# A change to a kernel

A Trainium2 kernel in raw Bass. Each change is traced through the code before it is run; then its result is given, and at the end why.

## The inputs

From the reference program:

~~~python
D_MODEL = 1024
BATCH = 1
SEQ = 256
DEPTH = 4
N_MIXERS = 3
N_MLA_LAYERS = (DEPTH + 2) // 3
N_SWA_LAYERS = (DEPTH + 1) // 3
N_FOX_LAYERS = DEPTH // 3
BLOCK = 128
NEG_INF = -1e30
RMS_EPS = 1e-6
LN_EPS = 1e-5
DEEPNORM_ALPHA = (2 * DEPTH) ** 0.25
DEEPNORM_BETA = (8 * DEPTH) ** -0.25
MLA_HEADS = 16
MLA_NOPE_DIM = 64
MLA_ROPE_DIM = 32
MLA_V_DIM = 64
MLA_Q_RANK = 384
MLA_KV_RANK = 256
ROPE_THETA = 10000.0
MLA_WIDTH = MLA_HEADS * MLA_V_DIM
MLA_IN = MLA_Q_RANK + MLA_KV_RANK + MLA_ROPE_DIM + MLA_WIDTH
SWA_Q_HEADS = 16
SWA_KV_HEADS = 4
SWA_GROUP = SWA_Q_HEADS // SWA_KV_HEADS
SWA_HEAD_DIM = 64
WINDOW = 128
SWA_WIDTH = SWA_Q_HEADS * SWA_HEAD_DIM
SWA_KV_WIDTH = SWA_KV_HEADS * SWA_HEAD_DIM
SWA_IN = 2 * SWA_WIDTH + 2 * SWA_KV_WIDTH
FOX_HEADS = 16
FOX_HEAD_DIM = 64
FOX_WIDTH = FOX_HEADS * FOX_HEAD_DIM
FOX_IN = 4 * FOX_WIDTH + FOX_HEADS
DEPTH_2 = 1
POOL_WINDOWS = (2, 4, 8, 16)
POOL_GROUPS = len(POOL_WINDOWS)
POOL_WIDTH = D_MODEL // 2
EPS = 1e-6
def setup_inputs(seed=0):
    out = dict(first_inputs(seed))
    for name, value in second_inputs(seed + 1).items():
        if name != "x":
            out[name + "_2"] = value
    return out
def setup_inputs(seed=0):
    import zlib
    import numpy as np
    out = dict(_drawn_inputs(seed))
    spreads = {}
    factors = {'mla_q_norm': 8.0,
     'mla_kv_norm': 8.0,
     'swa_sinks': 8.0,
     'b_ada_2': 4.449,
     'norm_mix_g_2': 8.0,
     'pool_scale_2': 3.227,
     'norm_ffn_g_2': 23.878,
     'norm_final_g_2': 7.813}
    for name, (base, spread) in spreads.items():
        noise = np.random.default_rng([zlib.crc32(name.encode()), seed]).standard_normal(out[name].shape)
        drawn = base * np.exp(spread * noise) if base else spread * noise
        out[name] = jnp.asarray(drawn.astype(out[name].dtype))
    for name, factor in factors.items():
        out[name] = (out[name] * factor).astype(out[name].dtype)
    return out
~~~

## The kernel

This version passes the check below. Parts that the changes do not touch are left out, as marked.

~~~python
import concourse.bass as bass
import numpy as np
from concourse import mybir
from contextlib import ExitStack
F32 = mybir.dt.float32
F32R = mybir.dt.float32r
U32 = mybir.dt.uint32
BF16 = mybir.dt.bfloat16
ALU = mybir.AluOpType
ACT = mybir.ActivationFunctionType
AX = mybir.AxisListType
P = 128
S = 256
B = S // P
D = 1024
KD = D // P
DEPTH = 4
ALPHA = float((2 * DEPTH) ** 0.25)
# ... lines 19 to 21 left out
HEADS = 16
HD = 64
Q_RANK, KV_RANK, ROPE = 384, 256, 32
MLA_DK = HD + ROPE
MLA_IN = Q_RANK + KV_RANK + ROPE + D
LATENT = Q_RANK + KV_RANK
MLA_GATE = LATENT + ROPE
# ... lines 29 to 31 left out
MOBA_HEADS = 8
# ... lines 33 to 35 left out
PG = len(POOL_WINDOWS)
# ... lines 37 to 41 left out
COLS = 512
CK = 4
CHUNK = CK * COLS
PIECE = CHUNK // 2
PACE = 15
PK = CK // 2
RAW = 2
RING = 4
# ... lines 50 to 55 stand in the diff
ARENA = NKEYS * S
X_TOK = 22528
REST = X_TOK + B * D
KEPT = [("ident", P), ("iota", NKEYS), ("zeros", P)]
# ... lines 60 to 100 left out
class Unit:
    def __init__(self, plan, kind, dst, how, ktiles=KD, cols=COLS, pieces=0, k0=0, col0=0, tiles=4, width=P, pair=None, at=0,
                 block=None, after=()):
        self.kind, self.dst, self.how = kind, dst, how
        self.ktiles, self.cols, self.pieces, self.k0, self.col0 = ktiles, cols, pieces, k0, col0
        self.tiles, self.width = tiles, width
        self.n = len(plan)
        self.at, self.block = at, block
        projected = [u.pair for u in plan if u.pair < PAIRS]
        self.pair = pair if pair is not None else PAIRS - 1 - projected[-1] if projected else 0
        same = [u for u in plan if u.pair == self.pair]
        self.before = after[0] if after else same[-1] if same else None
        last = plan[-1].count if plan else {"act": 0, "dve": 0}
        self.count = dict(last)
        self.pieces_done = (plan[-1].pieces_done if plan else 0) + pieces
        self.fulls = (plan[-1].fulls if plan else 0) + (pieces == 0)
        self.part_count = []
        for engine, _ in how:
            engines = ("act", "dve") if engine == "both" else (engine,)
            for e in engines:
                self.count[e] += 1
            self.part_count.append({e: self.count[e] for e in engines})
# ... lines 123 to 129 stand in the diff
          pool_w_in, pool_scale_in, aug_in, keys_in, x_spill, mod_rows, out):
    n_chunks = stream.shape[0]
    with ExitStack() as ctx:
        def sb(name, shape, dt=F32):
            return ctx.enter_context(nc.sbuf_tensor(name, shape, dt))
        def sem(name):
            return ctx.enter_context(nc.semaphore(name))
        raw = sb("raw", [P, RAW, CHUNK])
        w_hi = sb("w_hi", [P, RING, PIECE], F32R)
        w_lo = sb("w_lo", [P, RING, PIECE], F32R)
        xT_hi = sb("xT_hi", [P, KD, S], F32R)
        xT_lo = sb("xT_lo", [P, KD, S], F32R)
        arena = sb("arena", [P, ARENA])
# ... lines 143 to 159 left out
        banks = ctx.enter_context(nc.psum_tensor("banks", [P, 8, COLS], F32))
        def const(name):
            names = [n for n, _ in TABLES]
            a = sum(n for _, n in TABLES[:names.index(name)])
            n = dict(TABLES)[name]
            if a < KEPT_W:
                return kept[:, a:a + n]
            return arena[:, REST + a - KEPT_W:REST + a - KEPT_W + n]
        def cut(at, *dims):
            n = int(np.prod(dims))
            v = arena[:, at:at + n]
            if len(dims) == 1:
                return v
            names = "abc"[:len(dims)]
            spec = {names[k]: dims[k] for k in range(1, len(dims))}
            return v.rearrange(f"p ({' '.join(names)}) -> p {' '.join(names)}", **spec)
        def bank_of(unit, part):
            return banks[:, 2 * unit.pair + unit.at + part, :]
        def third_bank(L):
            return 2 * L["late"][1].pair + 1
        def score_bank(h, third):
            if third is None or h < 4:
                return banks[:, 4 + h % 2]
            return banks[:, (4, third, 5)[(h - 4) % 3]]
        ident = const("ident")
# ... lines 185 to 192 stand in the diff
        forget_mask = cut(11264, HEADS, 3, P)
        slope_mask = cut(11264, HEADS, 3 * P)
        forget = cut(10240, 3, S)[0:HEADS]
        ada_sum = [cut(21824, COLS), cut(32256, COLS), cut(26624, COLS)]
        moba = dict(mod=cut(0, 6, D), h=cut(6144, B, D), u=cut(8192, B, AW), q=cut(9216, B, AW), k=cut(10240, B, AW),
                    v=cut(11264, B, AW), gates=cut(12288, B, 2 * D), qT=cut(16384, 4, S), kT=cut(17408, 4, S),
                    o=cut(18432, B, AW), diffT=cut(20480, PG, S), m=cut(6144, B, D), pw=cut(26112, PG, P),
                    tmp=cut(27136, 4, MOBA_HEADS, 8), ps=cut(27392, PG),
# ... lines 201 to 224 left out
        plan = []
        def turn_units(dstT, tiles, width=P, how=COPY2, t_at=0):
            found = []
            for t0 in range(0, tiles, 4):
                n = min(4, tiles - t0)
                cuts = [(t_at + t0, t_at + t0 + min(n, 2))] + ([(t_at + t0 + 2, t_at + t0 + n)] if n > 2 else [])
                dst = [cut if dstT is None else dstT[0:width, cut[0]:cut[1]] for cut in cuts]
                found.append(Unit(plan, "turn", dst, how[:len(dst)], col0=t0, tiles=n, width=width))
            return found
        def split_turn_units(tiles, t_at=0):
            return turn_units(None, tiles, how=SPLIT2, t_at=t_at)
# ... lines 236 to 245 stand in the diff
            first = Unit(plan, "token", [x_tok[:, b, 0:COLS] for b in range(B)], [("dve", how)] * B, pieces=4)
            last = Unit(plan, "token", [x_tok[:, 0, COLS:D]], [("dve", how)], col0=COLS)
            other = Unit(plan, "token", [x_tok[:, 1, COLS:D]], [("dve", how)], col0=COLS, pieces=4, pair=last.pair, at=1,
                         after=(last.before,))
            return [first, last, other]
        def block_turn_units(closing, blocks=range(B), earlier=()):
            found = []
            for b in blocks:
                for half in range(2):
                    after = (earlier[half],) if earlier else (closing[0],) if closing else (None,)
                    found.append(Unit(plan, "turn", [(4 * half, 4 * half + 4, b)], [("both", "split")], col0=4 * half,
                                      pair=closing[0].pair if closing else b, at=half, block=b, after=after))
# ... lines 258 to 261 left out
        layers = []
        for l in range(DEPTH):
            kind = ("mla", "swa", "fox")[l % 3]
            L = dict(kind=kind, l=l)
            if l == 0:
                L["xT"] = block_turn_units(None)
            else:
                L["xT"] = layers[-1]["next"]
# ... lines 270 to 279 stand in the diff
            elif kind == "swa":
                L["gate"] = token_units(attn["gate"], D, SILU2)
                L["kv"] = [Unit(plan, "mixed", [attn["kT"][:, 0:2], attn["v"][:, :, 0:256]], COPY2, pieces=4)]
                L["q"] = feature_units(attn["qT"], KD, [("act", "scaled"), ("dve", "scaled")])
# ... lines 284 to 332 left out
        kept_loaded = sem("kept_loaded")
        x_loaded = [sem(f"x_loaded{b}") for b in range(B)]
        tables_loaded, ln_loaded, norm_loaded = sem("tables_loaded"), sem("ln_loaded"), sem("norm_loaded")
        spilled, keys_loaded, end_loaded = sem("spilled"), sem("keys_loaded"), sem("end_loaded")
        piece_hi, piece_lo, hidden_hi, hidden_lo = sem("piece_hi"), sem("piece_lo"), sem("hidden_hi"), sem("hidden_lo")
        fox_loaded, moba_loaded, g2_loaded = sem("fox_loaded"), sem("moba_loaded"), sem("g2_loaded")
        piece_landed = [sem(f"piece_landed{s}") for s in range(RAW * CK // PK)]
        piece_used, unit_full = sem("piece_used"), sem("unit_full")
        evac_act, evac_dve = sem("evac_act"), sem("evac_dve")
        x_ready, x_half, h_half = sem("x_ready"), sem("x_half"), sem("h_half")
        ln_used = sem("ln_used")
        dve_order, act_order = sem("dve_order"), sem("act_order")
# ... lines 345 to 351 stand in the diff
        out_full, out_taken, gated_heads = sem("out_full"), sem("out_taken"), sem("gated_heads")
        f_abs, f_exp, f_ready = sem("f_abs"), sem("f_exp"), sem("f_ready")
        f_stored, f_spread, f_masked = sem("f_stored"), sem("f_spread"), sem("f_masked")
        c_loaded, mod_stored, mod_loaded = sem("c_loaded"), sem("mod_stored"), sem("mod_loaded")
        bada_loaded, sum_cleared, ada_used = sem("bada_loaded"), sem("sum_cleared"), sem("ada_used")
        ada_summed = sem("ada_summed")
        c_silu, h_ready, merged_ready = sem("c_silu"), sem("h_ready"), sem("merged_ready")
        eps_ready = sem("eps_ready")
        shifted_ready, exp_ready, pick_ready = sem("shifted_ready"), sem("exp_ready"), sem("pick_ready")
        a_taken = sem("a_taken")
        wf_split = sem("wf_split")
        key_matched = sem("key_matched")
        hot_ready, g_full, g_taken = sem("hot_ready"), sem("g_full"), sem("g_taken")
        rms_ready, half_ready, root_ready, gained = sem("rms_ready"), sem("half_ready"), sem("root_ready"), sem("gained")
        stored = sem("stored")
        first_block, end_ready = sem("first_block"), sem("end_ready")
        evac_sem = {"act": evac_act, "dve": evac_dve}
        def wait_full(eng, unit):
            if unit.pieces:
                eng.wait_ge(piece_used, unit.pieces_done)
            else:
                eng.wait_ge(unit_full, unit.fulls)
        def wait_put(eng, units):
            for e in ("act", "dve"):
                counts = [part[e] for u in units for part in u.part_count if e in part]
                if counts:
                    eng.wait_ge(evac_sem[e], max(counts))
        def half_raw(s):
            return raw[:, s // 2, (s % 2) * PIECE:(s % 2 + 1) * PIECE]
        part_of_piece = []
        for unit in plan:
            for n in range(unit.pieces):
                if unit.kind in ("token", "feature", "mixed") and unit.ktiles > PK * n:
                    part_of_piece.append((min(PK, unit.ktiles - PK * n), unit.cols))
                else:
                    part_of_piece.append((PK, COLS))
        def used(view, piece):
            ktiles, cols = part_of_piece[piece]
# ... lines 390 to 395 stand in the diff
        n_pieces = 2 * (n_chunks - DEPTH * ADA_CHUNKS)
        FIRST_U = n_pieces - 2 * NKEYS
        FIRST_V = n_pieces - NKEYS
        HALF = NKEYS // 2
        PICK_EXP, PICK_TURNED = 13, 14
        @block.sync
        def _(sp):
            sp.dma_start(x_tok[:, 0], x_in[0:P, :]).then_inc(x_loaded[0], 16)
            split, summed, at = 0, 0, 0
            freed = []
            for L in layers:
# ... lines 407 to 411 left out
                at = out_chunks[-1] + 1
# ... lines 413 to 429 left out
            for n in (0, 1, 2, 3, 4, 5, 8, 9, 10, 11, 12, 13, 14, 15, 6, 7):
                for half in range(2):
                    sp.wait_ge(*freed[-2 * RAW])
                    s = len(freed) % (2 * RAW)
                    sp.dma_start(half_raw(s), stream[at + n][:, half * PIECE:(half + 1) * PIECE]).then_inc(piece_landed[s], 16)
# ... lines 435 to 437 left out
            with sp.Fori(at // RAW, n_chunks // RAW) as turn:
                for s in range(RAW):
                    for half in range(2):
                        sp.wait_ge(piece_lo, 2 * RAW * turn - 2 * RAW + 2 * s + half + 1 - 2 * DEPTH * ADA_CHUNKS)
                        sp.dma_start(half_raw(2 * s + half), stream[RAW * turn + s][:, half * PIECE:(half + 1) * PIECE]).then_inc(
# ... lines 443 to 449 left out
        def _(pool):
            def load(dst, src, signal):
                pool.dma_start(dst, src).then_inc(signal, 16)
# ... lines 453 to 456 left out
            def gate_heads(l):
# ... lines 458 to 464 left out
                if L["kind"] == "swa":
                    for taken, lo, hi in SWA_GROUPS:
                        pool.wait_ge(out_taken, HEADS * l + taken)
                        for b in range(B):
                            mine, by = (x[:, b, HD * (lo // 8 * 8):HD * (lo // 8 * 8 + 8)].rearrange("p (a n) -> p a n", a=2)[
                                :, :, HD * (lo % 8):HD * (lo % 8 + hi - lo)] for x in (o, gate))
                            ins = pool.tensor_tensor(mine, mine, by, ALU.mult)
                        ins.then_inc(gated_heads, 1)
                else:
                    for lo, hi in GATE_GROUPS:
                        pool.wait_ge(out_taken, HEADS * l + hi)
                        mine = o[:, :, lo * HD:hi * HD]
# ... lines 477 to 487 stand in the diff
                pool.tensor_tensor(tmp[1], x2, sin, ALU.mult)
                pool.tensor_tensor(tmp[2], x2, cos, ALU.mult)
                pool.tensor_tensor(tmp[3], x1, sin, ALU.mult).then_inc(queries_turned, 1)
                pool.wait_ge(queries_turned, turned[0] + 1)
                pool.tensor_tensor(x1, tmp[0], tmp[1], ALU.subtract)
                pool.tensor_tensor(x2, tmp[2], tmp[3], ALU.add).then_inc(queries_turned, 1)
                turned[0] += 2
                pool.wait_ge(queries_turned, turned[0])
# ... lines 496 to 501 left out
            for l in range(DEPTH):
# ... lines 503 to 509 left out
                if layers[l]["kind"] == "swa":
                    wait_full(pool, layers[l - 1]["oT"][1])
                    pool.wait_ge(tables_loaded, 16)
                    for h in range(HEADS):
                        slope = float(2.0 ** (-8.0 * (h + 1) / HEADS))
                        pool.tensor_scalar(slope_mask[:, h], const("dist"), -slope, None, ALU.mult).then_inc(slopes_ready, 1)
                if layers[l]["kind"] == "fox":
                    sums = x_spill[0:2].rearrange("a b n -> (a b n)")
                    pool.wait_ge(f_ready, 1)
                    pool.dma_start(sums.rearrange("(h t) -> h t", t=S), forget[:, 0]).then_inc(f_stored, 16)
                    pool.wait_ge(f_stored, 16)
                    spread = sums.rearrange("(h t) -> h t", t=S).partition_broadcast(P)
                    for part, block in ((1, 0), (2, 1)):
# ... lines 523 to 532 stand in the diff
                    load(moba["mod"][:, 0:3].rearrange("p a n -> p (a n)"), rows(mod_rows[0, 0:3 * D]), mod_loaded)
                    load(gain, rows(g2_in[0]), g2_loaded)
                    load(moba["pw"], pool_w_in, moba_loaded)
                    load(moba["ps"], pool_scale_in, moba_loaded)
                for i in range(ADA_UNITS):
                    n = ADA_UNITS * l + i
                    wait_put(pool, [layers[l]["ada"][i // 2]])
# ... lines 540 to 561 left out
        def _(pe):
            piece = [0]
            def bank_free(unit):
                if unit.before is not None and unit.pair < PAIRS:
                    wait_put(pe, [unit.before])
            def take_piece(ahead=0):
                pe.wait_ge(piece_lo, piece[0] + ahead + 1)
# ... lines 569 to 573 left out
            def parts_product(out, stationary, moving, first, last, **k):
                pe.matmul(out, stationary[0], moving[0], start=first, stop=False, **k)
                pe.matmul(out, stationary[0], moving[1], start=False, stop=False, **k)
                return pe.matmul(out, stationary[1], moving[0], start=False, stop=last, **k)
            def project(unit, late=()):
                bank_free(unit)
                two = [bank_of(unit, 0), bank_of(unit, 1)]
                k = 0
                for _ in range(unit.pieces):
# ... lines 583 to 585 left out
                    for kt in range(min(PK, unit.ktiles - k)):
                        first, last = k == 0, k == unit.ktiles - 1
                        a = unit.k0 + k
                        if unit.kind == "token":
# ... lines 590 to 595 stand in the diff
                                                   [x[:, kt, t * P:(t + 1) * P] for x in w], [xT_hi[:, a], xT_lo[:, a]],
                                                   first and t % 2 == 0, last, skip_group_check=True)
                        else:
                            for t in range(2):
# ... lines 600 to 607 left out
            def block_products(unit, block, bank, w, k, kt):
                first, last = k == 0, k == KD - 1
                x = [part[:, k, block * P:(block + 1) * P] for part in (xT_hi, xT_lo)]
                return parts_product(bank[:, 0:unit.cols], x, [part[:, kt, 0:unit.cols] for part in w], first, last,
                                     skip_group_check=True)
# ... lines 613 to 636 left out
            def turn(unit, src):
                bank_free(unit)
                if unit.block is not None:
                    for t in range(unit.tiles):
                        c = (unit.col0 + t) * P
                        mm = pe.transpose(bank_of(unit, 0)[:, t * P:(t + 1) * P], src[:, unit.block, c:c + P], ident)
                    mm.then_inc(unit_full, 1)
                    return
                for t in range(unit.tiles):
                    for b in range(B):
                        c = (unit.col0 + t) * unit.width
                        mm = pe.transpose(bank_of(unit, t // 2)[0:unit.width, (t % 2) * S + b * P:(t % 2) * S + (b + 1) * P],
                                          src[:, b, c:c + unit.width], ident)
                mm.then_inc(unit_full, 1)
# ... lines 651 to 721 left out
            def attention(heads, q, k, v, ada=(), late=(), beside=(), gated=None, third=None):
                g0 = heads_done[0]
                late_pair[0] = late
                def turn_probs(h):
                    g = g0 + h
                    pe.wait_ge(probs_ready, g + 1)
                    if g >= 2:
                        pe.wait_ge(out_taken, g - 1)
                    for c in range(3):
                        mm = pe.transpose(banks[:, 6 + g % 2, c * P:(c + 1) * P], probs[:, g % 2, c * P:(c + 1) * P], ident)
                    mm.then_inc(probsT_full, 1)
                def outputs(h):
                    g = g0 + h
                    pe.wait_ge(probsT_ready, g + 1)
                    o = banks[:, 6 + g % 2, 3 * P:3 * P + 2 * HD]
                    pt = probsT[:, g % 2]
                    pe.matmul(o[:, 0:HD], pt[:, 0:P], v(h, 0), start=True, stop=True, skip_group_check=True)
                    pe.matmul(o[:, HD:2 * HD], pt[:, P:2 * P], v(h, 0), start=False, stop=False, skip_group_check=True)
                    pe.matmul(o[:, HD:2 * HD], pt[:, 2 * P:3 * P], v(h, 1), start=False, stop=True,
                              skip_group_check=True).then_inc(out_full, 1)
                for i in range(heads + 2):
                    if i == 0 and i in ada:
                        wait_put(pe, late[:1])
                        ada_chunk(0)
                    if beside and i == 2:
                        wait_put(pe, late)
                    if third is not None and i >= 3:
                        if i % 2 and i + 1 < heads:
                            pair_scores(i + 1, q, k, third)
                    elif i != 1 and max(i + 1, 2) < heads:
                        scores(max(i + 1, 2), q, k)
                    if i and i in ada:
                        wait_put(pe, late)
                        ada_chunk(ada.index(i))
                    if 1 <= i <= heads:
                        turn_probs(i - 1)
                    if i == heads + 1 and gated is not None:
                        turn_gated(gated[0], 0, gated[1])
                    if i >= 2:
                        outputs(i - 2)
                    if 0 <= i - 2 < 4 * len(beside):
                        project_half(beside[(i - 2) // 4], (i - 2) % 4)
                heads_done[0] += heads
            def open_layer(unit, turned, ready, count, src, between=None):
                def turn_block(b):
                    for half in range(2):
                        pe.wait_ge(ready, count + 2 * b + half + 1)
# ... lines 769 to 781 left out
            for L in layers:
# ... lines 783 to 787 left out
                    open_first(opening, L["xT"])
                if L["kind"] == "mla":
                    for u in L["w_in"][1:]:
                        project(u)
# ... lines 792 to 817 stand in the diff
                    for u in L["gate"][1:] + L["kv"] + L["q"][:1]:
                        project(u)
                    wait_put(pe, L["kv"] + L["q"][:1])
                    def half(h):
                        return HD * (h // SWA_GROUP % 2)
                    def queries(n):
                        h = SWA_ORDER[n]
                        return attn["qT"][half(h):half(h) + HD, h // 8 * 4 + h % 4]
                    def keys(n):
# ... lines 827 to 836 left out
                else:
# ... lines 838 to 849 left out
                    queries = lambda h: attn["qT"][HD * (h % 2):HD * (h % 2 + 1), h // 2]
                    keys = lambda h: attn["kT"][HD * (h % 2):HD * (h % 2 + 1), h // 2]
# ... lines 852 to 859 left out
                project_closing(L["out"][1:])
            open_layer(M["u"][0], M["hT"], h_half, 0, moba["h"], lambda: ada_rows(DEPTH - 1))
            for u in M["q"] + M["k"] + M["gates"][:2]:
                project(u)
# ... lines 864 to 870 stand in the diff
            bank_free(unit)
            pe.wait_ge(moba_loaded, 48)
            wait_put(pe, M["u"])
            for g in range(PG):
# ... lines 875 to 880 left out
            wait_put(pe, M["qT"] + M["kT"])
            queries = lambda h: moba["qT"][HD * (h % 2):HD * (h % 2 + 1), h // 2]
            keys = lambda h: moba["kT"][HD * (h % 2):HD * (h % 2 + 1), h // 2]
# ... lines 884 to 988 left out
        def _(act):
            order = [0]
            def link(ins):
                order[0] += 1
# ... lines 993 to 1008 stand in the diff
                evacuate_only(unit)
                split_ahead(unit.pieces_done)
            def evacuate_only(unit):
                for part, (engine, how) in enumerate(unit.how):
                    if engine == "dve":
                        continue
                    wait_full(act, unit)
                    dst = unit.dst[part]
# ... lines 1017 to 1026 stand in the diff
                        for t in range(2):
                            ins = act.activation(xT_hi[:, dst[0] + t], bank_of(unit, part)[:, t * S:(t + 1) * S], ACT.Copy,
                                                 scale=moba["ps"][:, dst[0] + t:dst[0] + t + 1])
                        ins.then_inc(evac_act, 1)
                        continue
                    n = int(np.prod(dst.shape[1:]))
                    src = bank_of(unit, part)[0:dst.shape[0], 0:n]
                    if len(dst.shape) == 3:
                        src = src.rearrange("p (a n) -> p a n", a=dst.shape[1])
                    if how == "scaled":
                        act.activation(dst, src, ACT.Copy, scale=HD ** -0.5).then_inc(evac_act, 1)
                        continue
                    fn = {"copy": ACT.Copy, "split": ACT.Copy, "silu": ACT.Silu, "sigmoid": ACT.Sigmoid}[how]
                    act.activation(dst, src, fn).then_inc(evac_act, 1)
            heads_done = [0]
            def attention(heads, kind, last=None, mix=None, beside=()):
                g0 = heads_done[0]
                before = beside[0].pieces_done - beside[0].pieces if beside else 0
                for i in range(heads + 1):
                    if i < heads:
                        g = g0 + i
                        act.wait_ge(max_ready, g + 1)
                        if g >= 2:
                            act.wait_ge(probsT_full, g - 1)
                        if g >= 4:
                            act.wait_ge(out_taken, g - 3)
                        if kind == "swa":
                            act.activation(sink_exp[:, g % 4], neg_max[:, g % 4], ACT.Exp, bias=sink[:, SWA_ORDER[i]:SWA_ORDER[i] + 1])
                        for b, (lo, hi) in enumerate(((0, P), (P, 3 * P))):
                            ins = act.activation(probs[:, g % 2, lo:hi], s_sb[:, g % 2, lo:hi], ACT.Exp, scale=-1.0,
                                                 bias=neg_max[:, g % 4, b:b + 1], accum_out=row_sum[:, g % 4, b:b + 1])
                        ins.then_inc(probs_ready, 1)
                    if i == 1 and last is not None:
                        evacuate_only(last)
                    if i == 1 and mix is not None:
                        evacuate_only(mix)
                        split_ahead(mix.pieces_done)
                    if i >= 1:
                        g = g0 + i - 1
                        act.wait_ge(probsT_full, g + 1)
                        if g >= 2:
                            act.wait_ge(out_full, g - 1)
                        act.activation(probsT[:, g % 2], banks[:, 6 + g % 2, 0:384], ACT.Copy).then_inc(probsT_ready, 1)
                    if i == 2 and last is not None and not beside:
                        split_ahead(last.pieces_done)
                    if beside and i >= 4 and i % 2 == 0:
                        split_ahead(before + i // 2 - 1)
                heads_done[0] += heads
# ... lines 1075 to 1088 left out
            for L in layers:
# ... lines 1090 to 1097 left out
                if L["kind"] == "mla":
                    for u in L["w_in"][0:2]:
                        evacuate(u)
                    wait_put(act, L["w_in"][0:2])
                    for b in range(B):
                        for a, (lo, hi) in enumerate(((0, Q_RANK), (Q_RANK, LATENT))):
                            link(act.activation(mla["o"][:, b, 0:hi - lo], mla["h"][:, b, lo:hi], ACT.Square,
                                                accum_out=small[:, 8 + 2 * a + b:9 + 2 * a + b]))
                    link(act.activation(small[:, 12:14], small[:, 8:10], ACT.Sqrt, bias=small[:, 5:6], scale=1.0 / Q_RANK))
                    act.activation(small[:, 14:16], small[:, 10:12], ACT.Sqrt, bias=small[:, 5:6],
# ... lines 1108 to 1114 stand in the diff
                    for b, u in enumerate(L["q_up"][1:]):
# ... lines 1116 to 1131 stand in the diff
                    for u in L["gate"] + L["kv"] + L["q"][:1]:
                        evacuate(u)
                    split_ahead(L["late"][1].pieces_done - 1)
                else:
# ... lines 1136 to 1249 left out
            act.activation(y_end[:, 0], y_end[:, 0], ACT.Copy, scale=small[:, 2:3]).then_inc(rms_ready, 1)
            act.wait_ge(root_ready, 2)
            act.wait_ge(gained, 2)
            act.activation(y_end[:, 1, 0:COLS], y_end[:, 1, 0:COLS], ACT.Copy, scale=small[:, 3:4]).then_inc(half_ready, 1)
        @block.vector
        def _(dve):
            order = [0]
            def link(ins):
                order[0] += 1
                ins.then_inc(dve_order, 1)
                dve.wait_ge(dve_order, order[0])
            def note(ins):
                order[0] += 1
                ins.then_inc(dve_order, 1)
# ... lines 1264 to 1275 stand in the diff
                    split_next()
            def evacuate(unit):
                split_ahead(unit.pieces_done - 1)
                evacuate_only(unit)
                split_ahead(unit.pieces_done)
            def evacuate_only(unit):
                for part, (engine, how) in enumerate(unit.how):
# ... lines 1283 to 1285 left out
                    dst = unit.dst[part]
                    bank = bank_of(unit, part)
                    if engine == "both":
                        dve.wait_ge(evac_act, unit.part_count[part]["act"])
                        lo, hi = dst[0:2]
                        n = P if len(dst) == 3 else S
                        block = slice(dst[2] * P, (dst[2] + 1) * P) if len(dst) == 3 else slice(0, S)
                        if how == "split":
                            ins = dve.tensor_tensor(xT_lo[:, lo:hi, block], bank[:, 0:(hi - lo) * n].rearrange("p (a n) -> p a n", a=hi - lo),
                                                    xT_hi[:, lo:hi, block].bitcast(F32), ALU.subtract)
                        else:
                            dve.wait_ge(moba_loaded, 48)
                            for t in range(2):
                                ins = dve.scalar_tensor_tensor(out=xT_lo[:, lo + t], in0=bank[:, t * S:(t + 1) * S],
# ... lines 1300 to 1310 stand in the diff
                    if len(dst.shape) == 3:
                        src = src.rearrange("p (a n) -> p a n", a=dst.shape[1])
                    if how == "copy":
                        ins = dve.tensor_copy(dst, src)
                    elif how == "three_parts":
# ... lines 1316 to 1318 left out
                        ins = dve.tensor_tensor(picked[:, 4], g_rest, picked[:, 3], ALU.subtract)
                    elif how == "scaled":
                        ins = dve.tensor_scalar(dst, src, HD ** -0.5, None, ALU.mult)
                    elif how == "residual":
                        ins = dve.scalar_tensor_tensor(out=dst, in0=dst, scalar=ALPHA, in1=src, op0=ALU.mult, op1=ALU.add)
                    elif how == "add_bias":
                        ins = dve.tensor_scalar(dst, src, bf[:, 0:1], None, ALU.add)
# ... lines 1326 to 1328 left out
                    elif how == "gate_attn":
                        dve.wait_ge(evac_dve, unit.part_count[part]["dve"] - 1)
# ... lines 1331 to 1333 left out
                    elif how == "gate1":
                        dve.wait_ge(evac_dve, unit.part_count[part]["dve"] - 1)
                        link(dve.tensor_tensor(gated[:, 0], src, moba["mod"][:, 2, unit.col0:unit.col0 + COLS], ALU.mult))
                        ins = dve.tensor_tensor(dst, dst, gated[:, 0], ALU.add)
                    ins.then_inc(evac_dve, 1)
# ... lines 1339 to 1495 left out
            for L in layers:
# ... lines 1497 to 1507 left out
                if L["kind"] == "mla":
# ... lines 1509 to 1521 left out
                    for b in range(B):
                        kr = mla["h"][:, b, LATENT:MLA_GATE]
                        rotate(kr[:, 0:16], kr[:, 16:32], const("mcos")[:, 16 * b:16 * b + 16], const("msin")[:, 16 * b:16 * b + 16],
                               [mla["tmp"][:, t, 0] for t in range(4)], None)
                    dve.sem_inc(k_roped, 1)
                    evacuate(L["w_in"][2])
# ... lines 1528 to 1541 stand in the diff
                    attention(HEADS, "mla", float(MLA_DK ** -0.5), mla["o"], l, queries_left)
                elif L["kind"] == "swa":
                    for u in L["gate"]:
                        evacuate(u)
# ... lines 1546 to 1812 left out
    def product(w, tiles=KD, cols=None):
# ... lines 1814 to 1884 left out
~~~

## The check

Each version is built for the chip and then run in the instruction-level simulator with its race detector on. The run must end, and the outputs must be finite and agree with the reference within bounds. A version can fail by a data race, a semaphore race, a deadlock, NaN or inf, wrong values, a read of memory that it has not written, or a refusal by the build. The simulator fills memory that was never written with NaN and refuses most reads of bytes that still belong to an earlier tile. The race detector takes semaphore waits and drains, with what follows from them, as order. Queue order serves between TensorE's matmuls and transposes, except in the row-tile case below; on another engine it does not order a compute instruction's write after an earlier compute instruction's read, whatever the distance. It also counts as data races, when nothing orders them, two engines on one PSUM bank and 32-partition quadrant, reads included; two matmuls from different row tiles of one tiling mode into one bank and quadrant; and two Pool instructions in which different Q7 cores both read or both write the same 16 partitions, the cores being counted from each operand's start partition. A wait on an engine's compute instruction covers its earlier compute instructions. Most reads of SBUF or PSUM bytes last written under another tensor's name are refused, padding included.

## Change 1, to the kernel above

~~~diff
--- before.py
+++ after.py
@@ -50,6 +50,7 @@
 PAIRS = 2
 ADA_UNITS = 6 * D // COLS // DEPTH
 CHUNK_ORDER = dict(swa=((6, 10), (4, 6), (0, 4)), fox=((8, 10), (0, 8), (12, 16), (10, 12)))
+ROPE_GROUPS = tuple((-(-n * COLS // MLA_DK), -(-(n + 1) * COLS // MLA_DK)) for n in range(3))
 GATE_GROUPS = ((0, 4), (4, 8), (8, 12), (12, 15), (15, 16))
 SWA_ORDER = (0, 4, 1, 5, 2, 6, 3, 7, 8, 12, 9, 13, 10, 14, 11, 15)
 SWA_GROUPS = ((4, 0, 2), (8, 2, 4), (12, 8, 10), (14, 10, 11), (16, 11, 12))
@@ -123,7 +124,7 @@
         plan.append(self)
 COPY2 = [("act", "copy"), ("dve", "copy")]
 SILU2 = [("act", "silu"), ("act", "silu")]
-HEADS2 = [("act", "keys_values"), ("dve", "keys_values")]
+KEYS_VALUES = [("act", "keys"), ("dve", "copy")]
 SPLIT2 = [("both", "split"), ("both", "split")]
 SIGM2 = [("act", "sigmoid"), ("act", "sigmoid")]
 def build(nc, x_in, stream, table_in, bands_in, ln_in, mla_norm_in, sinks_in, wf_in, bf_in, c_in, bada_in, g2_in,
@@ -185,8 +186,8 @@
         x_tok = cut(X_TOK, B, D)
         ln_gb = cut(28928, 2, D)
         gain = cut(31232, D)
-        mla = dict(h=cut(0, B, MLA_IN), q=cut(3392, B, HEADS * MLA_DK), kv=cut(6464, B, HEADS * 2 * HD),
-                   k=cut(10560, B, HEADS * MLA_DK), qT=cut(13632, HEADS, S), kT=cut(17728, HEADS, S),
+        mla = dict(h=cut(0, B, MLA_IN), q=cut(3392, B, HEADS * MLA_DK), v=cut(6464, B, D), krT=cut(8512, 1, S),
+                   qT=cut(13632, HEADS, S), kT=cut(17728, HEADS, S),
                    o=cut(10560, B, D), tmp=cut(27200, 4, HEADS, 16), g=cut(28224, LATENT))
         attn = dict(qT=cut(0, KD, S), kT=cut(2048, KD, S), v=cut(4096, B, D), gate=cut(6144, B, D),
                     o=cut(8192, B, D))
@@ -236,10 +237,6 @@
         def token_units(dst, width, how=COPY2, pieces=4, at=None, **k):
             return [Unit(plan, "token", [dst[:, b, c:min(c + COLS, width)] for b in range(B)], how,
                          cols=min(COLS, width - c), pieces=pieces, **k) for c in (range(0, width, COLS) if at is None else at)]
-        def heads_of(b, lo, hi):
-            k = mla["k"][:, b].rearrange("p (h d) -> p h d", d=MLA_DK)[:, lo:hi, 0:HD]
-            v = mla["kv"][:, b].rearrange("p (h d) -> p h d", d=2 * HD)[:, lo:hi, HD:]
-            return k, v
         def feature_units(dst, tiles, how=COPY2):
             return [Unit(plan, "feature", [dst[:, t:t + 2], dst[:, t + 2:t + 4]], how, pieces=4) for t in range(0, tiles, 4)]
         def closing_units(how):
@@ -270,10 +267,11 @@
             if kind == "mla":
                 L["w_in"] = token_units(mla["h"], MLA_IN)
                 L["cT"] = split_turn_units(5)
+                L["krT"] = [Unit(plan, "turn", [mla["krT"][0:ROPE, 0:1]], [("act", "copy")], tiles=1, width=ROPE, pair=L["cT"][1].pair,
+                                 at=1, after=(L["cT"][1].before,))]
                 L["q_up"] = token_units(mla["q"], HEADS * MLA_DK, ktiles=3, pieces=2)
-                L["kv_up"] = [Unit(plan, "token", [heads_of(b, c, c + COLS // P) for b in range(B)], HEADS2, pieces=1, ktiles=2, k0=3)
-                              for c in range(0, HEADS, COLS // P)]
-                L["kT"] = turn_units(mla["kT"], HEADS, MLA_DK)
+                L["kv_up"] = [Unit(plan, "latent", [mla["kT"][0:HD, h:h + 4], mla["v"][:, :, h * HD:(h + 4) * HD]], KEYS_VALUES,
+                                   pieces=1, ktiles=2, k0=3) for h in range(0, HEADS, 4)]
                 L["qT"] = turn_units(mla["qT"], HEADS, MLA_DK)
                 L["late"] = L["qT"][2:]
                 L["oT"] = split_turn_units(KD)
@@ -345,7 +343,7 @@
         var_ready, dev_ready = sem("var_ready"), sem("dev_ready")
         squares_ready, latent_ready, gate_silu = sem("squares_ready"), sem("latent_ready"), sem("gate_silu")
         q_roped, k_roped, k_built = sem("q_roped"), sem("k_roped"), sem("k_built")
-        queries_turned = sem("queries_turned")
+        queries_turned, rope_placed = sem("queries_turned"), sem("rope_placed")
         scores_full, max_ready = sem("scores_full"), sem("max_ready")
         slopes_ready = sem("slopes_ready")
         probs_ready, probsT_full, probsT_ready = sem("probs_ready"), sem("probsT_full"), sem("probsT_ready")
@@ -390,6 +388,13 @@
             if (ktiles, cols) == (PK, COLS):
                 return view
             return view.rearrange("p (k n) -> p k n", n=COLS)[:, 0:ktiles, 0:cols]
+        latent_piece = {unit.pieces_done - 1 for unit in plan if unit.kind == "latent"}
+        def columns(view, piece, landed=False):
+            if piece >= len(part_of_piece):
+                return view
+            if piece in latent_piece:
+                return view.rearrange("p (a c d) -> p a c d" if landed else "p (c a d) -> p a c d", c=2, d=HD)
+            return used(view, piece)
         block = ctx.enter_context(nc.Block())
         ADA_CHUNKS = ADA_UNITS * KD // CK
         ADA_LANDED = 16 * DEPTH * ADA_CHUNKS // RAW
@@ -477,11 +482,11 @@
                         pool.tensor_tensor(mine, mine, gate[:, :, lo * HD:hi * HD], ALU.mult).then_inc(gated_heads, 1)
                 pool.wait_ge(gated_heads, len(GATE_GROUPS) * (l + 1))
             turned = [0]
-            def rotate_queries(b):
-                q = mla["q"][:, b].rearrange("p (h d) -> p h d", d=MLA_DK)
+            def rotate_queries(b, lo, hi):
+                q = mla["q"][:, b].rearrange("p (h d) -> p h d", d=MLA_DK)[:, lo:hi]
                 x1, x2 = q[:, :, HD:HD + 16], q[:, :, HD + 16:]
-                cos, sin = (const(name)[:, 16 * b:16 * b + 16].unsqueeze(1).broadcast_to([P, HEADS, 16]) for name in ("mcos", "msin"))
-                tmp = [mla["tmp"][:, t] for t in range(4)]
+                cos, sin = (const(name)[:, 16 * b:16 * b + 16].unsqueeze(1).broadcast_to([P, hi - lo, 16]) for name in ("mcos", "msin"))
+                tmp = [mla["tmp"][:, t, lo:hi] for t in range(4)]
                 if turned[0]:
                     pool.wait_ge(queries_turned, turned[0])
                 pool.tensor_tensor(tmp[0], x1, cos, ALU.mult)
@@ -523,10 +528,12 @@
                         load(forget_mask[:, :, part], spread[:, :, block * P:(block + 1) * P], f_spread)
                 if layers[l]["kind"] == "mla":
                     pool.wait_ge(tables_loaded, 16)
-                    pool.wait_ge(k_roped, l // 3 + 1)
-                    wait_put(pool, layers[l]["q_up"])
-                    for b in range(B):
-                        rotate_queries(b)
+                    wait_put(pool, layers[l]["krT"])
+                    load(mla["kT"][HD:MLA_DK], mla["krT"][0:ROPE, 0].unsqueeze(1).broadcast_to([ROPE, HEADS, S]), rope_placed)
+                    for u, (lo, hi) in zip(layers[l]["q_up"], ROPE_GROUPS):
+                        wait_put(pool, [u])
+                        for b in range(B):
+                            rotate_queries(b, lo, hi)
                     pool.sem_inc(q_roped, 1)
                 gate_heads(l)
                 if l == DEPTH - 1:
@@ -590,6 +597,16 @@
                             for b in range(B):
                                 mm = parts_product(two[b][:, 0:unit.cols], [x[:, a, b * P:(b + 1) * P] for x in (xT_hi, xT_lo)],
                                                    [x[:, kt, 0:unit.cols] for x in w], first, last)
+                        elif unit.kind == "latent":
+                            for t in range(2):
+                                mm = parts_product(two[0][:, t * S:(t + 1) * S],
+                                                   [x[:, 0, kt * 256 + t * P:kt * 256 + (t + 1) * P] for x in w],
+                                                   [xT_hi[:, a], xT_lo[:, a]], first and t == 0, last, skip_group_check=True)
+                            for b in range(B):
+                                mm = parts_product(two[1][:, b * 256:(b + 1) * 256],
+                                                   [x[:, a, b * P:(b + 1) * P] for x in (xT_hi, xT_lo)],
+                                                   [x[:, 1, kt * 256:(kt + 1) * 256] for x in w], first and b == 0, last,
+                                                   skip_group_check=True)
                         elif unit.kind == "feature":
                             for t in range(4):
                                 mm = parts_product(two[t // 2][:, (t % 2) * S:(t % 2 + 1) * S],
@@ -792,26 +809,26 @@
                     pe.wait_ge(latent_ready, l // 3 + 1)
                     for u in L["cT"]:
                         turn(u, mla["h"])
+                    pe.wait_ge(k_roped, l // 3 + 1)
+                    for u in L["krT"]:
+                        turn(u, mla["h"][:, :, LATENT:MLA_GATE])
                     wait_put(pe, L["cT"][:1])
                     for u in L["q_up"]:
                         project(u)
                     wait_put(pe, L["cT"])
                     for u in L["kv_up"]:
                         project(u)
-                    pe.wait_ge(k_built, l // 3 + 1)
-                    for u, ready in zip(L["kT"], L["kv_up"]):
-                        wait_put(pe, [ready])
-                        turn(u, mla["k"])
                     pe.wait_ge(q_roped, l // 3 + 1)
                     for u in L["qT"][:2]:
                         turn(u, mla["q"])
-                    wait_put(pe, L["kT"] + L["qT"][:1])
+                    wait_put(pe, L["kv_up"] + L["qT"][:1])
+                    pe.wait_ge(rope_placed, 16 * (l // 3 + 1))
                     queries, keys = lambda h: mla["qT"][0:MLA_DK, h], lambda h: mla["kT"][0:MLA_DK, h]
                     first_scores(queries, keys)
                     for u in L["qT"][2:]:
                         turn(u, mla["q"])
                     wait_put(pe, L["qT"][1:2])
-                    attention(HEADS, queries, keys, lambda h, b: mla["kv"][:, b, 2 * HD * h + HD:2 * HD * (h + 1)],
+                    attention(HEADS, queries, keys, lambda h, b: mla["v"][:, b, HD * h:HD * (h + 1)],
                               ada=(0, 5, 7, 9, 11, 13), late=L["late"], gated=(l, mla["o"]))
                     o = mla["o"]
                 elif L["kind"] == "swa":
@@ -864,7 +881,7 @@
             pe.wait_ge(q_roped, 3)
             for u in M["qT"]:
                 turn(u, moba["q"])
-            pe.wait_ge(k_built, 3)
+            pe.wait_ge(k_built, 1)
             for u in M["kT"]:
                 turn(u, moba["k"])
             unit = M["diffT"][0]
@@ -993,16 +1010,16 @@
                 ins.then_inc(act_order, 1)
                 act.wait_ge(act_order, order[0])
             done = [0]
-            def split_piece(p, s, ada_landed=ADA_LANDED, part=lambda view: view):
+            def split_piece(p, s, ada_landed=ADA_LANDED, part=lambda view, landed=False: view):
                 act.wait_ge(piece_landed[s], 4 * p + 16 + ada_landed)
-                act.activation(part(w_hi[:, s]), part(half_raw(s)), ACT.Copy).then_inc(piece_hi, 1)
+                act.activation(part(w_hi[:, s]), part(half_raw(s), True), ACT.Copy).then_inc(piece_hi, 1)
             def split_ahead(pieces):
                 while done[0] < pieces + RING:
                     if done[0] >= RING:
                         act.wait_ge(piece_used, done[0] - RING + 1)
                     earlier = sum(done[0] >= L["out"][0].pieces_done - L["out"][0].pieces + RING for L in layers)
                     split_piece(done[0] // RING * RING, done[0] % RING, earlier * ADA_LANDED // DEPTH,
-                                lambda view: used(view, done[0]) if done[0] < len(part_of_piece) else view)
+                                lambda view, landed=False: columns(view, done[0], landed))
                     done[0] += 1
             def evacuate(unit):
                 split_ahead(unit.pieces_done - 1)
@@ -1017,10 +1034,11 @@
                     if how == "split":
                         block = slice(dst[2] * P, (dst[2] + 1) * P) if len(dst) == 3 else slice(0, S)
                         dst = xT_hi[:, dst[0]:dst[1], block]
-                    if how == "keys_values":
-                        src = bank_of(unit, part).rearrange("p (h d) -> p h d", d=2 * HD)
-                        act.activation(dst[0], src[:, :, 0:HD], ACT.Copy)
-                        act.activation(dst[1], src[:, :, HD:], ACT.Copy).then_inc(evac_act, 1)
+                    if how == "keys":
+                        for odd in range(2):
+                            src = bank_of(unit, part)[HD * odd:HD * (odd + 1)].rearrange("p (a n) -> p a n", a=2)
+                            ins = act.activation(dst.rearrange("p (a c) n -> p a c n", c=2)[:, :, odd], src, ACT.Copy)
+                        ins.then_inc(evac_act, 1)
                         continue
                     if how == "pool_scale":
                         act.wait_ge(moba_loaded, 48)
@@ -1108,7 +1126,7 @@
                                    scale=1.0 / KV_RANK).then_inc(squares_ready, 1)
                     evacuate(L["w_in"][2])
                     split_ahead(L["w_in"][3].pieces_done - 2)
-                    for u in L["w_in"][3:] + L["cT"]:
+                    for u in L["w_in"][3:] + L["cT"] + L["krT"]:
                         evacuate_only(u)
                     evacuate(L["q_up"][0])
                     wait_put(act, L["w_in"])
@@ -1116,16 +1134,7 @@
                         ins = act.activation(mla["h"][:, b, MLA_GATE:], mla["h"][:, b, MLA_GATE:], ACT.Silu)
                         evacuate(u)
                     ins.then_inc(gate_silu, 1)
-                    act.wait_ge(k_roped, l // 3 + 1)
-                    for b, u in enumerate(L["kv_up"]):
-                        if b < B:
-                            kh = mla["k"][:, b].rearrange("p (h d) -> p h d", d=MLA_DK)
-                            ins = act.activation(kh[:, :, HD:],
-                                                 mla["h"][:, b, LATENT:MLA_GATE].unsqueeze(1).broadcast_to([P, HEADS, ROPE]), ACT.Copy)
-                            if b == B - 1:
-                                ins.then_inc(k_built, 1)
-                        evacuate(u)
-                    for u in L["kT"] + L["qT"]:
+                    for u in L["kv_up"] + L["qT"]:
                         evacuate(u)
                 elif L["kind"] == "swa":
                     act.wait_ge(fox_loaded, 48)
@@ -1264,12 +1273,12 @@
             def settle():
                 dve.wait_ge(dve_order, order[0])
             done = [0]
-            def split_rest(s, part=lambda view: view):
-                dve.tensor_tensor(part(w_lo[:, s]), part(half_raw(s)), part(w_hi[:, s].bitcast(F32)),
+            def split_rest(s, part=lambda view, landed=False: view):
+                dve.tensor_tensor(part(w_lo[:, s]), part(half_raw(s), True), part(w_hi[:, s].bitcast(F32)),
                                   ALU.subtract).then_inc(piece_lo, 1)
             def split_next():
                 dve.wait_ge(piece_hi, done[0] + 1)
-                split_rest(done[0] % RING, lambda view: used(view, done[0]) if done[0] < len(part_of_piece) else view)
+                split_rest(done[0] % RING, lambda view, landed=False: columns(view, done[0], landed))
                 done[0] += 1
             def split_ahead(pieces):
                 while done[0] < pieces + RING:
@@ -1300,11 +1309,6 @@
                                                                scalar=moba["ps"][:, lo + t:lo + t + 1],
                                                                in1=xT_hi[:, lo + t].bitcast(F32), op0=ALU.mult, op1=ALU.subtract)
                         ins.then_inc(evac_dve, 1)
-                        continue
-                    if how == "keys_values":
-                        src = bank.rearrange("p (h d) -> p h d", d=2 * HD)
-                        dve.tensor_copy(dst[0], src[:, :, 0:HD])
-                        dve.tensor_copy(dst[1], src[:, :, HD:]).then_inc(evac_dve, 1)
                         continue
                     n = int(np.prod(dst.shape[1:]))
                     src = bank[0:dst.shape[0], 0:n]
@@ -1528,14 +1532,10 @@
                     split_ahead(L["w_in"][3].pieces_done - 2)
                     for u in L["w_in"][3:] + L["cT"]:
                         evacuate_only(u)
-                    for u in L["q_up"]:
+                    for u in L["q_up"] + L["kv_up"]:
                         evacuate(u)
-                    for u in L["kv_up"]:
-                        evacuate(u)
-                    for u in L["kT"] + L["qT"][:2]:
+                    for u in L["qT"][:2]:
                         evacuate_only(u)
-                        if u is L["kT"][1]:
-                            split_ahead(u.pieces_done)
                     def queries_left():
                         for u in L["qT"][2:]:
                             evacuate(u)
~~~

### Trace

1. Hunks in order.
 - `ROPE_GROUPS`: three head ranges derived from COLS=512, MLA_DK=96.
 - `KEYS_VALUES` replaces `HEADS2`: ACT does keys, DVE a copy.
 - `mla`: drops `kv` and `k`; adds `v` at 6464 and `krT` at 8512.
 - `heads_of` is removed.
 - Plan: new `krT` turn unit, `kv_up` of kind "latent", `kT` turn units gone.
 - Semaphore `rope_placed` added.
 - `latent_piece` and `columns`: reordered weight split.
 - Pool: `rotate_queries(b, lo, hi)` per group, plus a DMA from `krT` into `kT[64:96]`.
 - PE: latent products, `krT` turn, new waits, `v` read from `mla["v"]`, `k_built` count 3 becomes 1.
 - ACT/DVE: `split_piece`/`split_rest` views, keys evacuation, key build removed, lists changed.

2. Arena ranges. `h` is 2*1696=3392, so 0..3392. `q` is 3392..6464. `v` is 6464..8512 and `krT` 8512..8768. `o` is 10560..12608, `qT` 13632..17728, `kT` 17728..21824. `tmp` is 4*16*16=1024, 27200..28224. None of these overlap.

3. Does the reordered weight piece match its readers? The landed piece is 1024 columns, (a c d) with a=8, c=2, d=64, so a = kt*4+head and c = key or value. The split view is (c a d): keys at 0..511, values at 512..1023. PE's `x[:, 0, kt*256 + t*P ...]` for kt=1, t=1 is 384..511, which are heads 2 and 3 of k-tile 1. Values `x[:, 1, kt*256:(kt+1)*256]` cover four heads of 64. In `part_of_piece`, a latent piece gets (PK, COLS), and `columns` tests `latent_piece` before `used`. The layouts agree, apart from the definition of `w` in the omitted lines.

4. Latent accumulation. Bank 0: t=0 starts with `first and t == 0`, which clears the bits of the whole bank in all four quadrants. At t=1 the first write finds its columns clear and overwrites, then adds; k=1 adds everywhere. The Trainium skill's PSUM page allows exactly this idiom with disjoint columns. Bank 1 with b=0,1 is the same. Widths are 2*256=512, one bank.

5. Keys evacuation. For odd=1, the source is partitions 64..127 of the bank viewed as a=2, n=256; the destination is heads 1 and 3 of the four, partitions 0..63. Tile t holds heads 2t and 2t+1, so the head mapping is right. Both are 4-byte SBUF/PSUM operands on ScalarE. The increment sits on the second instruction, and ACT's earlier one is covered by it.

6. Unit `krT` shares a pair with `cT[1]` but uses `at=1`. `cT[1]` has one tile, hence one bank at part 0, so the banks differ. The next unit on that pair, `q_up[1]`, has `before` = `krT`, whose only part is ACT. Can PE overwrite `cT[1]`'s bank while DVE still reads it? PE waits `piece_lo` for its pieces. Call `q_up`'s pieces p0..p5. DVE runs `split_ahead(L["w_in"][3].pieces_done - 2)`, which reaches p1 only. It then evacuates `w_in[3:] + cT`, and p2 is split inside `evacuate(q_up[0])`. `q_up[1]` needs p2, so its `piece_lo` wait covers DVE's earlier read of `cT[1]`. Ordered.

7. Rope part of the keys. DVE increments `k_roped` after `rotate` for both blocks; PE waits it before turning `h[:, :, LATENT:MLA_GATE]`. ACT copies to `krT[0:32]`, Pool waits `wait_put(krT)` and loads 32 partitions broadcast over 16 heads into `kT[64:96]`. PE waits `rope_placed` at 16*(l//3+1): 16 for l=0 and 32 for l=3. Keys land in partitions 0..63, disjoint from the DMA. `k_built` was met once in each of the two MLA layers by the removed ACT line, so 3 becoming 1 fits its removal.

8. Queries. Evaluate `-(-n * COLS // MLA_DK)`: n=0 gives 0; n=1 gives -(-512//96) = 6; n=2 gives -(-1024//96) = 11; n=3 gives 16. The groups are (0,6), (6,11), (11,16). `q_up` unit 0 writes columns 0..511, unit 1 512..1023, unit 2 1024..1535.
 Group 0 includes head 5, at columns 480..575. Its rope part is `q[:, :, HD:HD + 16]` at 544..559 and `q[:, :, HD + 16:]` at 560..575. Both lie in unit 1's columns.
 Group 1 includes head 10, at 960..1055, rope 1024..1055, in unit 2's columns.

9. Is there another wait that covers this? Pool's sequence is `wait_put(pool, layers[l]["krT"])`, the load, then `wait_put(pool, [u])` with u=`q_up[0]`, then `rotate_queries(b, 0, 6)` for b=0,1. `wait_put` takes only the part counts of `q_up[0]`; `q_up[1]` has one more on evac_act and evac_dve. `queries_turned` is Pool's own. The removed `wait_put(pool, layers[l]["q_up"])` was what covered all three units.
 In the other direction, neither ACT nor DVE waits on Pool before writing `q` for `q_up[1]`. PE's wait on `q_roped` comes after every `q_up` projection. So ACT's copy of b=0 columns 512..1023 and DVE's copy for b=1 are unordered with Pool's reads and writes of 544..575.

10. Does timing hide it? Right after `q_up[0]` is put, Pool multiplies head 5's columns while PE may still be projecting `q_up[1]`, with evacuation following. Pool would use old bytes, and the later copy would replace the rotated result with unrotated data. Group 1 repeats this with head 10 against `q_up[2]`. Group 2, heads 11..15 from column 1056, is fully covered by unit 2.

11. Remaining places. The `tmp[:, t, lo:hi]` slices are disjoint by group and the rotation is linked by `queries_turned`. The value read `mla["v"][:, b, HD*h:...]` is covered by `wait_put(pe, L["kv_up"] + L["qT"][:1])`. No fault is seen there.

12. Weighing. The unordered accesses to `mla["q"]` for heads 5 and 10 exist on every schedule, from layer 0 on. Stale or never-written rope inputs, and then wrong queries, would follow from the same place, but the race detector should meet the pair of unordered accesses first. The forecast is a data race between Pool's rotation and the ACT/DVE evacuation of the next `q_up` unit.

Verdict before the run: it fails with a data race (chance of passing: 3 in 100).

### Result

The version read memory that it had not written, or went out of bounds.

~~~text
RuntimeError: Attempt to read data for sbuf tensor arena (id: 11) accessed memory that's partially uninitialized
~~~

## Trying a fix

Step 8 found it, with steps 9 and 10. The message names `arena`, which holds `mla["q"]`; its id 11 is no address. Rounding up puts head 5 behind `q_up[0]` and head 10 behind `q_up[1]`, so Pool reads unwritten rope columns. Both bounds must round down, keeping per-unit overlap.

~~~diff
--- before.py
+++ after.py
@@ -51,5 +51,5 @@
 ADA_UNITS = 6 * D // COLS // DEPTH
 CHUNK_ORDER = dict(swa=((6, 10), (4, 6), (0, 4)), fox=((8, 10), (0, 8), (12, 16), (10, 12)))
-ROPE_GROUPS = tuple((-(-n * COLS // MLA_DK), -(-(n + 1) * COLS // MLA_DK)) for n in range(3))
+ROPE_GROUPS = tuple((n * COLS // MLA_DK, (n + 1) * COLS // MLA_DK) for n in range(3))
 GATE_GROUPS = ((0, 4), (4, 8), (8, 12), (12, 15), (15, 16))
 SWA_ORDER = (0, 4, 1, 5, 2, 6, 3, 7, 8, 12, 9, 13, 10, 14, 11, 15)
~~~

The groups become (0, 5), (5, 10) and (10, 16), ending at columns 480, 960 and 1536, within the 512, 1024 and 1536 that their units have written. All heads are still rotated once, and no count or space changes. The remaining risk is a fault behind the first read: the split view of the latent pieces rests on a left-out definition of `w`, and the new `krT` bank order has not yet been run through. Chance of passing: 86 in 100.

The patched version passed the check.

The run confirms that the version with the rounded-down groups passes the whole check, latent products and `krT` order included; the patched version was not run on a chip. The patch cures the fault: each group now touches just columns that its wait covers. The wait per unit stays; heads 5 and 10 are rotated one unit later. The printed code shows no other place to mend.

## Why change 1 failed

The check's rule decides: Pool's read of never-written memory is refused. Before the change, `wait_put(pool, layers[l]["q_up"])` covered all three units, so the head boundaries did not matter.

A chip could give wrong values (not run): nothing orders Pool's rotation against the ACT and DVE copies of the next unit, and a later copy can leave a straddling head unrotated.

The trace in hindsight. Steps 8 and 9 reached the right lines and the right missing wait. Step 12 went wrong in ranking the outcome: "the race detector should meet the pair of unordered accesses first". It assumed that a race report comes before a memory report, without asking which access runs first.

Step 10 had already put Pool's read right after `q_up[0]` is put, with `q_up[1]` possibly still being projected. In that order the read comes before the copy that would complete the racing pair. Step 10 called the data "old bytes", but no printed line writes the `q` range, 3392..6464, before the `q_up` copies in layer 0. Step 12 itself listed "never-written rope inputs" and still placed them second. The race is real as well, and the patched version's groups remove it.

To carry over. When one wait for all producers is split into a wait per unit, compute the last column that each group touches and compare it with the last column written by the units waited for so far; heads of 96 do not divide blocks of 512. If the early read is, like Pool's here, an elementwise instruction's read of SBUF, is the first use of the bytes and runs before their writer, expect the uninitialized-read check to stop the run before the race is reported.
